# A change to a kernel

A Trainium2 kernel in raw Bass. Each change is traced through the code before it is run; then its result is given, and at the end why.

## The inputs

From the reference program:

~~~python
D_MODEL = 1024
BATCH = 1
SEQ = 512
DEPTH = 2
N_MIXERS = 2
HEAD_DIM = 64
ROPE_THETA = 10000.0
NORM_EPS = 1e-6
Q_BLOCK = 128
NSA_Q_HEADS = D_MODEL // HEAD_DIM
NSA_KV_HEADS = 4
NSA_GROUP = NSA_Q_HEADS // NSA_KV_HEADS
CMP_BLOCK = 32
CMP_STRIDE = 16
CMP_HIDDEN = 4 * HEAD_DIM
SEL_BLOCK = 64
SEL_TOPK = 8
SEL_Q_CHUNK = 32
NSA_WINDOW = 512
NSA_IN = NSA_Q_HEADS * HEAD_DIM + 6 * NSA_KV_HEADS * HEAD_DIM + 3 * NSA_Q_HEADS
SWA_Q_HEADS = D_MODEL // HEAD_DIM
SWA_KV_HEADS = 2
SWA_GROUP = SWA_Q_HEADS // SWA_KV_HEADS
SWA_WINDOW = 128
SWA_IN = SWA_Q_HEADS * HEAD_DIM + 2 * SWA_KV_HEADS * HEAD_DIM
MLP_HIDDEN = 4 * D_MODEL
DEPTH_2 = 1
GRID_W = 64
MEM_LEN = 256
HG_HEADS = 8
HG_DIM = 128
HG_WIDTH = HG_HEADS * HG_DIM
HG_CHUNK = 64
NA_HEADS = 8
NA_DIM = 64
NA_WIDTH = NA_HEADS * NA_DIM
NA_KH = 8
NA_KW = 16
CA_HEADS = 4
CA_DIM = 128
CA_WIDTH = CA_HEADS * CA_DIM
N_BRANCH = 3
D_FF = 2816
CONV_W = 3
EPS = 1e-6
F_FLOOR = 1e-12
MASK_NEG = -1e30
def setup_inputs(seed=0):
    out = dict(first_inputs(seed))
    for name, value in second_inputs(seed + 1).items():
        if name != "x":
            out[name + "_2"] = value
    return out
def setup_inputs(seed=0):
    import zlib
    import numpy as np
    out = dict(_drawn_inputs(seed))
    spreads = {}
    factors = {'nsa_phi_b1': 8.0,
     'nsa_phi_b2': 4.521,
     'swa_sinks': 5.165,
     'norm_mix_2': 8.0,
     'hg_gnorm_2': 8.0,
     'na_rpb_2': 30.488,
     'mem_norm_2': 8.0,
     'norm_ffn_2': 7.258,
     'conv_b_2': 39.517,
     'norm_final_2': 7.889}
    for name, (base, spread) in spreads.items():
        noise = np.random.default_rng([zlib.crc32(name.encode()), seed]).standard_normal(out[name].shape)
        drawn = base * np.exp(spread * noise) if base else spread * noise
        out[name] = __import__('jax').numpy.asarray(drawn.astype(out[name].dtype))
    for name, factor in factors.items():
        out[name] = (out[name] * factor).astype(out[name].dtype)
    return out
~~~

## The kernel

This version passes the check below. Parts that the changes do not touch are left out, as marked.

~~~python
import itertools
from contextlib import ExitStack
import numpy as np
import concourse.bass as bass
# ... lines 5 to 10 stand in the diff
AX = mybir.AxisListType
P = 128
S = 512
D = 1024
NT = S // P
DC = D // P
HD = 64
FFC = 2816 // P
GC = FFC // 2
NCMP = (S - 32) // 16 + 1
EPS = 1e-6
NEG = -1e30
# ... lines 23 to 26 left out
def constant_tables():
    p = np.arange(P)
    parts = {}
    parts["ident"] = np.eye(P)
    parts["ones"] = np.ones((P, P))
    rot = np.zeros((P, P))
    for m in range(P):
        if m % HD < HD // 2:
            rot[m + HD // 2, m] = -1.0
        else:
            rot[m - HD // 2, m] = 1.0
    parts["rot"] = rot
# ... lines 39 to 46 stand in the diff
    for b in range(NT):
        parts[f"cmp{b}"] = np.where(np.arange(NCMP)[None] * 16 + 31 <= b * P + p[:, None], 0.0, NEG)
    parts["cmp_any"] = np.stack([(b * P + p >= 31) * 1.0 for b in range(NT)], 1)
    c = np.arange(64)
    start = np.clip(c - 8, 0, 48)
    col = np.where((c[None] >= start[:, None]) & (c[None] < start[:, None] + 16), 0.0, NEG)
    parts["na_cols"] = np.concatenate([col, col], 0)
    parts["eps"] = np.full((P, 1), EPS)
    parts["half_pi"] = np.full((P, 1), np.pi / 2)
    off, at = {}, 0
# ... lines 57 to 62 stand in the diff
        masks[:, n] = same & ((p[:, None] // h) % 2 != (p[None] // h) % 2)
    return np.concatenate([a.astype(np.float32) for a in parts.values()], 1), off, masks
# ... lines 65 to 71 left out
def build(nc, T, out):
    _, off, _ = constant_tables()
    ctx = ExitStack()
    def sb(name, shape, dt=F32, stack=None):
        return (stack or ctx).enter_context(nc.sbuf_tensor(name, shape, dt))
    sems = {}
    def sem(name):
        if name not in sems:
            sems[name] = ctx.enter_context(nc.semaphore(name))
        return sems[name]
    with ExitStack() as over:
        GATE = sb("GATE", [P, DC, S], F32, over)
    X = sb("X", [P, DC, S])
    x_spill = nc.dram_tensor("x_spill", (P, DC, S), F32, kind="Internal").ap()
# ... lines 86 to 97 stand in the diff
    zeros = sb("zeros", [P, 1])
    cosT = sb("cosT", [P, S])
    sinT = sb("sinT", [P, S])
    tmp = [sb(f"tmp{i}", [P, S]) for i in range(2)]
    with ExitStack() as over:
# ... lines 103 to 108 stand in the diff
    stat = [sb(f"stat_{n}", [P, 8]) for n in ("neg", "four", "sum", "inv")]
# ... lines 110 to 118 left out
    with ExitStack() as over:
        sc = [sb(f"sc{i}", [P, S], F32, over) for i in range(2)]
        pr = [sb(f"pr{i}", [P, S], F32, over) for i in range(4)]
        QS = [sb(f"QS{i}", [P, S], F32R, over) for i in range(2)]
        with ExitStack() as one:
            KS = sb("KS", [P, 2, S], F32, one)
            KW = sb("KW", [P, 2, S], F32, one)
            VS = sb("VS", [P, NT, 2 * P], F32, one)
# ... lines 127 to 134 left out
            BIAS = sb("BIAS", [P, NJ, 64], F32, one)
# ... lines 136 to 142 stand in the diff
        with ExitStack() as one:
# ... lines 144 to 147 left out
        VV = [sb(f"VV{i}", [P, NT, P], F32R, over) for i in range(2)]
# ... lines 149 to 174 left out
    PA = [bank("PA0"), bank("PA1")]
    with ExitStack() as over:
        ACCS = over.enter_context(nc.psum_tensor("ACCS", [P, 2 * S], F32))
    PS = [bank("PS0"), bank("PS1")]
    with ExitStack() as over:
        HTP = over.enter_context(nc.psum_tensor("HTP", [P, 2, S], F32))
    PT = [bank("PT0"), bank("PT1")]
# ... lines 182 to 188 stand in the diff
    panel_ready = sem("panel_ready")
    panel_free = sem("panel_free")
# ... lines 191 to 193 left out
    def sl(n, lo=0, hi=None):
        a, w = off[n]
        return cst[:, a + lo:a + (w if hi is None else hi)]
    ident, ones, rot = sl("ident"), sl("ones"), sl("rot")
    def view(name):
        return T[name].rearrange("(k p) n -> p k n", p=P)
    def panel(w, k0, kc, n0):
        h = (kc + 1) // 2
        return [(lambda r, a=a, b=b: r[:, a:b, :], w[:, k0 + a:k0 + b, bass.ds(n0, P)])
                for a, b in ((0, h), (h, kc))]
    w_nsa, w_nsao, w_swa, w_swao = view("nsa_w_in"), view("nsa_w_out"), view("swa_w_in"), view("swa_w_out")
    w_up = [T["mlp_w_up"][l].rearrange("(k p) n -> p k n", p=P) for l in range(2)]
# ... lines 206 to 208 left out
    w_up2, w_dn2 = view("w_up_2"), view("w_down_2")
    def pair(w, n0, gap):
# ... lines 211 to 223 stand in the diff
    run(2, DC, lambda i: panel(w_nsa, 0, DC, D + 512 + i * P))
    run(2, DC, lambda i: panel(w_nsa, 0, DC, D + 1024 + i * P))
# ... lines 226 to 228 left out
        run(4, DC, lambda i, gp=gp: pair(w_nsa, gp * 512 + i * HD, 256))
    run(1, DC, lambda i: [(lambda r: r[:, 0:4, 0:48], w_nsa[:, 0:4, D + 1536:D + 1584]),
                          (lambda r: r[:, 4:8, 0:48], w_nsa[:, 4:8, D + 1536:D + 1584])])
    OUT0 = {"nsa": count_panels()}
# ... lines 233 to 235 left out
    MLP0 = [count_panels()]
# ... lines 237 to 252 left out
    GATES0 = {}
    def branch_runs(x, n):
        GATES0[x] = count_panels()
# ... lines 256 to 264 left out
    run(4, DC, lambda i: panel(w_in2, 0, DC, 5 * D + 1536 + i * P))
# ... lines 266 to 276 stand in the diff
            for entry in RUNS:
# ... lines 278 to 281 left out
                if isinstance(entry[0], str):
                    if attend:
                        attend(entry[0], [(p + j, (p + j) % 2, k) for j, (k, _) in enumerate(entry[1])])
                    else:
                        for j, (k, loads) in enumerate(entry[1]):
                            emit(e, p + j, (p + j) % 2, k, loads)
# ... lines 288 to 307 stand in the diff
        [(T["ada_b"].rearrange("l (j p) -> (l j) p", p=P), 0)],
# ... lines 309 to 325 left out
    NORM_MIX, MEM_NORM, NORM_FFN, NORM_FINAL, GNORM, COND = 64, 72, 80, 88, 96, 97
# ... lines 327 to 339 left out
        hi, other = QS[h % 2][lo:lo + HD, :], QS[h % 2][HD - lo:P - lo, :]
# ... lines 341 to 343 left out
        hi = dst[0][near, :]
# ... lines 345 to 499 left out
    block = ctx.enter_context(nc.Block())
# ... lines 501 to 512 stand in the diff
    @block.gpsimd
# ... lines 514 to 530 stand in the diff
        c = Counts()
# ... lines 532 to 555 left out
    def _(pe):
# ... lines 557 to 561 left out
        def transposes(srcs, n=P, m=P, bank=None, need=None):
# ... lines 563 to 565 left out
            for b, a in enumerate(srcs):
# ... lines 567 to 588 stand in the diff
            for t in range(part * size, part * size + size):
                if t == 0:
                    if p >= 2:
                        pe.wait_ge(panel_free, p - 1)
# ... lines 593 to 604 left out
        def panel_half(p, half):
# ... lines 606 to 618 left out
            if half == 1:
                mm.then_inc(panel_ready, 1)
                c["panel"] += 1
        def first_pair(x, n):
            p, ready = c["panel"], c["normed"] - DC
            a, b = p % 2, 1 - p % 2
# ... lines 625 to 647 stand in the diff
            b = len(kcs)
            if c["fresh"]:
# ... lines 650 to 662 stand in the diff
            u, r = c["turned"], c["copied"]
# ... lines 664 to 666 left out
            pe.matmul(PT[u % 2][:, :], rot, tmp[r % 2][:, :], start=True, stop=True).then_inc(sem("turned"), 1)
# ... lines 668 to 674 left out
        def project(posts, x, N=S, first=None, between=None):
# ... lines 676 to 689 left out
        def col_sums(n, N=S, bank=PS[0]):
# ... lines 691 to 697 left out
        def row_sums(N=S, bank=PS[0]):
# ... lines 699 to 720 left out
        def spread(N=S, bank=PS[1]):
# ... lines 722 to 730 stand in the diff
        def attention(which):
# ... lines 732 to 802 left out
            else:
# ... lines 804 to 810 stand in the diff
# ... lines 811 to 819 left out
        def column_pairs(n):
            def pair(k):
# ... lines 822 to 825 left out
                if k == DC - 1:
# ... lines 827 to 832 stand in the diff
# ... lines 833 to 889 left out
# ... lines 890 to 896 stand in the diff
        summed_rows()
        norm_phase()
        project([rotate, turn] + [rotate] * 8, H)
# ... lines 900 to 906 stand in the diff
# ... lines 907 to 976 left out
# ... lines 977 to 982 stand in the diff
        c["normed"] += DC
        c["fresh"] = 1
        def turn_out(k):
# ... lines 986 to 992 stand in the diff
# ... lines 993 to 998 left out
    def _(act):
# ... lines 1000 to 1004 left out
        def link(ins):
            c["chain"] += 1
            ins.then_inc(achain, 1)
            act.wait_ge(achain, c["chain"])
        def aux(dst, src, name):
            act.dma_start(dst, src).then_inc(sem(name), 16)
        def squares(src, n, N=S, taken=None):
            for k in range(n):
                r = c["squares"]
                if r >= 2:
                    act.wait_ge(sem("square_used"), r - 1)
                if taken is not None:
                    act.wait_ge(sem("turned_taken"), taken + k + 1)
                if c["x_ready"]:
                    act.wait_ge(sem("x_ready"), c["x_ready"] + k + 1 - DC)
# ... lines 1020 to 1028 stand in the diff
                act.wait_ge(panel_free, p0 + k + 1)
                act.activation(tmp[4 + r % 2][:], src(k), ACT.Square).then_inc(sem("squared"), 1)
# ... lines 1031 to 1033 left out
            act.wait_ge(sem("square_used"), c["squares"])
# ... lines 1035 to 1038 left out
        def inverse_root(sums=PS[0], dst=PS[1], N=S, done="rms"):
            link(act.activation(tmp[3][:, 0:N], sums[:, 0:N], ACT.Ln, bias=sl("eps"), scale=1.0 / D))
            act.activation(dst[:, 0:N], tmp[3][:, 0:N], ACT.Exp, scale=-0.5).then_inc(sem(done), 1)
        def root(N=S, bank=PS[0]):
            act.activation(roots[:, 0:N // P], bank[:, 0:N // P], ACT.Sqrt, bias=sl("eps"), scale=1.0 / D).then_inc(sem("rooted"), 1)
        def scale_hi(dst, n, scale, shift, N=S):
# ... lines 1045 to 1054 left out
        zero_col = zeros[:, 0:1]
        def attention(which, before=None):
# ... lines 1057 to 1115 left out
        def mod_load(m):
            if m >= DC + 2:
                act.wait_ge(sem("mod_acc"), m - 1)
            act.dma_start(AD1[:, m % 2], ada_piece(m)).then_inc(sem(f"mod_loaded{m % 2}"), 16)
# ... lines 1120 to 1125 left out
        def mlp(l):
            if l == 0:
                mod_load(3 * DC)
# ... lines 1129 to 1145 stand in the diff
            act.wait_ge(sem("h_lo"), c["normed"])
        def norm(scale, shift):
            c["x_ready"] += DC
# ... lines 1149 to 1159 stand in the diff
            for src, row in c_tiles[r]:
# ... lines 1161 to 1174 left out
        squares(xs, DC, taken=DC + 4)
# ... lines 1176 to 1218 left out
        phase_end()
# ... lines 1220 to 1226 stand in the diff
        phase_end()
# ... lines 1228 to 1230 left out
        act.wait_ge(sem("rpb_eight"), 16)
# ... lines 1232 to 1238 stand in the diff
        norm(col1(NORM_MIX), None)
        def gate_sigmoid(h, j):
            p = HG0 + 5 * h
            act.wait_ge(panel_ready, p + j + 1)
            if j == 1 and h:
                act.wait_ge(panel_free, p)
# ... lines 1245 to 1331 left out
        for k in range(DC):
            act.wait_ge(sem("merged"), k + 1)
            act.activation(H[0][:, k, :], PA[(GATES0["ca"] + DC + k) % 2][:], ACT.Copy).then_inc(sem("merged_hi"), 1)
            if k + 2 < DC:
# ... lines 1336 to 1346 stand in the diff
        panel_squares(xs, OUT0["ffn"], weigh)
# ... lines 1348 to 1356 left out
    def _(dve):
# ... lines 1358 to 1362 left out
        def link(ins):
            c["chain"] += 1
            ins.then_inc(dchain, 1)
            dve.wait_ge(dchain, c["chain"])
# ... lines 1367 to 1371 left out
        def split_out(dst, k, src, N=S, last=None):
            link(dve.tensor_copy(dst[0][:, k, 0:N], src))
            return dve.tensor_tensor(dst[1][:, k, 0:N], src, dst[0][:, k, 0:N].bitcast(F32), ALU.subtract)
        def panel_here():
# ... lines 1376 to 1381 stand in the diff
            if r >= 2:
                dve.wait_ge(sem("turned"), c["turned"])
            dve.tensor_scalar(tmp[r % 2][:, 0:N], pa[:, 0:N], scale, None, ALU.mult).then_inc(sem("copied"), 1)
# ... lines 1385 to 1393 left out
        def take_blocks(dst, nb=NT, bank=None):
            taken(lambda bank: dve.tensor_copy(dst, bank[:, 0:nb * P].rearrange("p (b n) -> p b n", b=nb)[:, :, 0:dst.shape[-1]]), bank)
        def project(items, N=S, between=None):
# ... lines 1397 to 1412 left out
        def rstd(N=S):
# ... lines 1414 to 1419 left out
        def norm(src, dst, n=DC, N=S, inverse=PS[1]):
            for i in range(n + 1):
                if i < n:
                    r = c["normed"]
                    if r >= 2:
                        dve.wait_ge(sem("h_full"), r - 1)
                    dve.tensor_tensor(tmp[r % 2][:, 0:N], src(i), inverse[:, 0:N], ALU.mult).then_inc(sem("normed"), 1)
                    c["normed"] += 1
# ... lines 1428 to 1434 stand in the diff
            c["rms"] += 1
# ... lines 1436 to 1440 left out
                dve.scalar_tensor_tensor(X[:, k, :], tmp[4 + k % 2][:], coef(k), X[:, k, :], ALU.mult, ALU.add).then_inc(sem("x_ready"), 1)
            c["squares"] += DC
        def add_square():
# ... lines 1444 to 1450 left out
            else:
# ... lines 1452 to 1459 stand in the diff
                else:
                    dve.tensor_tensor(dst[:, k, :], pa[:], dst[:, k, :], ALU.add).then_inc(panel_free, 1)
                if k < DC - 1:
                    add_square()
                if after and k:
                    after(k - 1)
            c["squares"] += 1
            if after:
                after(DC - 1)
        def attention(which, before=None):
# ... lines 1470 to 1545 left out
        def out_split(n):
            for k in range(n):
                c["of"] += 1
                dve.wait_ge(sem("of_hi"), c["of"])
# ... lines 1550 to 1566 stand in the diff
                w = ADA_FIRST[k]
# ... lines 1568 to 1578 left out
        def mod_apply(n):
# ... lines 1580 to 1582 left out
            for t, m in enumerate((1, 2, 4, 5)):
                if m // 2 == g:
                    link(dve.scalar_tensor_tensor(coefA[:, l, t, :], modT[:, l, m * 8:m * 8 + 8], 1.0,
# ... lines 1586 to 1591 stand in the diff
                else:
                    dve.tensor_tensor(Y[:, k, :], pa[:], Y[:, k, :], ALU.add).then_inc(panel_free, 1)
                if k == 0 and g:
                    mod_apply(2 + g)
# ... lines 1596 to 1615 stand in the diff
                    collect_squared(False, Y)
# ... lines 1617 to 1628 left out
        link(dve.tensor_scalar(tmp[1][:], tmp[0][:], sl("inv"), None, ALU.mult))
# ... lines 1630 to 1658 left out
        xs = lambda k: X[:, k, :]
        coef = lambda l, t: (lambda k: coefA[:, l, t, k:k + 1])
        dve.wait_ge(sem("inverse"), 2)
        norm(xs, H, inverse=tmp[2])
# ... lines 1663 to 1697 left out
        phase_end()
# ... lines 1699 to 1708 stand in the diff
        norm(xs, H)
        project([("rope", KS[:, 0, :], 1.0), ("turn", VS[:, :, 0:P], 1.0)] + [("rope", Y[:, k, :], HD ** -0.5) for k in range(8)])
        phase_end()
# ... lines 1712 to 1721 stand in the diff
        norm(xs, H)
        pview = lambda bank: bank[:].rearrange("p (b n) -> p b n", b=NT)
        def take_level(h, lv, r):
# ... lines 1725 to 1728 left out
            if lv == 0:
                ins = dve.tensor_tensor(diag, pview(PS[r % 2]), ident.rearrange("p (a n) -> p a n", a=1).broadcast_to([P, NT, P]), ALU.mult)
# ... lines 1731 to 1782 left out
                    def total(i, t=HTP):
                        return t[:].rearrange("p a (g s n) -> p a g s n", g=g, s=2)[:, :, :, i, 0:1]
# ... lines 1785 to 1833 left out
        for k in range(DC):
            pa = gated(k)
# ... lines 1836 to 1842 left out
        for k in range(DC):
            pa = gated(k)
# ... lines 1845 to 1866 stand in the diff
# ... lines 1867 to 1884 left out
    consts, _, masks = constant_tables()
# ... lines 1886 to 1907 left out
~~~

## The check

Each version is built for the chip and then run in the instruction-level simulator with its race detector on. The run must end, and the outputs must be finite and agree with the reference within bounds. A version can fail by a data race, a semaphore race, a deadlock, NaN or inf, wrong values, a read of memory that it has not written, or a refusal by the build. The simulator fills memory that was never written with NaN and refuses most reads of bytes that still belong to an earlier tile.

## Change 1, to the kernel above

~~~diff
--- before.py
+++ after.py
@@ -5,6 +5,8 @@
 from concourse import mybir
 F32 = mybir.dt.float32
 F32R = mybir.dt.float32r
+F16 = mybir.dt.float16
+BF16 = mybir.dt.bfloat16
 I32 = mybir.dt.int32
 ACT = mybir.ActivationFunctionType
 ALU = mybir.AluOpType
@@ -39,8 +41,7 @@
     inv = (1.0 / (10000.0 ** (np.arange(0, HD, 2) / HD)).astype(np.float32)).astype(np.float32)
     parts["inv"] = inv[p % (HD // 2)][:, None]
     key = np.arange(S)
-    for b in range(NT):
-        parts[f"causal{b}"] = np.where(key[None, :(b + 1) * P] <= b * P + p[:, None], 0.0, NEG)
+    parts["causal"] = np.where(key[None] <= (NT - 1) * P + p[:, None], 0.0, NEG)
     j = np.arange(P)
     parts["band"] = np.concatenate([np.where(j[None] > p[:, None], 0.0, NEG),
                                     np.where(j[None] <= p[:, None], 0.0, NEG)], 1)
@@ -57,6 +58,8 @@
     for n, a in parts.items():
         off[n] = (at, a.shape[1])
         at += a.shape[1]
+    for b in range(NT):
+        off[f"causal{b}"] = (off["causal"][0] + (NT - 1 - b) * P, (b + 1) * P)
     masks = np.zeros((P, 7, P), np.int32)
     for n, h in enumerate(LEVELS[:7]):
         same = p[:, None] // (2 * h) == p[None] // (2 * h)
@@ -86,12 +89,16 @@
     with ExitStack() as over:
         ADAH = sb("ADAH", [P, 4, ADA_N], F32, over)
     with ExitStack() as over:
+        H16 = [sb(f"H16_{i}", [P, DC, S], F16, over) for i in range(2)]
+        WH_mlp = sb("WH_mlp", [P, 2, 2, DC, P], F16, over)
+        RAWX_mlp = sb("RAWX_mlp", [P, 2, DC, P], F32, over)
+    with ExitStack() as over:
         KEPT = [sb(f"KEPT{i}", [P, DC, S], F32, over) for i in range(2)]
     H = [sb(f"H{i}", [P, DC, S], F32R) for i in range(2)]
     Y = sb("Y", [P, DC, S])
     RAW = sb("RAW", [P, 2, GC, P])
     W = [sb(f"W{i}", [P, 2, GC, P], F32R) for i in range(2)]
-    cst = sb("cst", [P, sum(w for _, w in off.values())])
+    cst = sb("cst", [P, constant_tables()[0].shape[1]])
     cols = sb("cols", [P, 4, P])
     modT = sb("modT", [P, 2, 48])
     coefA = sb("coefA", [P, 2, 4, DC])
@@ -103,6 +110,14 @@
         TURN0 = sb("TURN0", [P, 4, S], F32R, over)
     tmp += [sb(f"tmp{i}", [P, S]) for i in range(2, 6)]
     small = sb("small", [P, 16])
+    ones16 = sb("ones16", [P, P], BF16)
+    wsq = sb("wsq", [P, 8])
+    wroot, hroot = sb("w_root", [P, 8], I32), sb("h_root", [P, 1], I32)
+    wscale, winv = (sb(f"w_{n}", [P, 8]) for n in ("scale", "inv"))
+    hbound = sb("hbound", [P, 18])
+    hscale = sb("hscale", [P, 3])
+    hcoef = sb("hcoef", [P, 2, DC])
+    taps = sb("taps", [P, 2, 3])
     sinks = sb("sinks", [P, 2, 16])
     roots = sb("roots", [P, 8])
     peak4, sum4 = (sb(f"{n}4", [P, 2, NT]) for n in ("peak", "sum"))
@@ -136,7 +151,15 @@
     with ExitStack() as over:
         sb("A_lower", [P, DC, S], F32, over)
         HK = sb("hg_K", [P, 2, S], F32, over)
+    with ExitStack() as over:
+        sb("A_whole", [P, 2 * GC * S - DC * P // 2], F32, over)
+        JUNK_mlp = sb("JUNK_mlp", [P, DC, P], BF16, over)
     A = [sb(f"A{i}", [P, GC, S], F32R) for i in range(2)]
+    with ExitStack() as over:
+        WH_ffn = sb("WH_ffn", [P, 2, 2, DC, P], F16, over)
+        JUNK_ffn = sb("JUNK_ffn", [P, DC, P], BF16, over)
+        sb("OT_upper", [P, NT * D - DC * P // 2], F32, over)
+        RAWX_ffn = sb("RAWX_ffn", [P, 2, DC, P], F32, over)
     KM = sb("KM", [P, 4, 256])
     VM = sb("VM", [P, 2, S])
     with ExitStack() as over:
@@ -182,7 +205,7 @@
     with ExitStack() as over:
         ACCO = over.enter_context(nc.psum_tensor("ACCO", [P, 2 * S], F32))
     PO = [bank("PO0"), bank("PO1")]
-    w_loaded = [sem("w_loaded0"), sem("w_loaded1")]
+    w_loaded = [sem(f"w_loaded{i}") for i in range(4)]
     w_hi = sem("w_hi")
     w_hi_used = sem("w_hi_used")
     w_split = sem("w_split")
@@ -211,13 +234,16 @@
         return [(lambda r: r[:, 0:DC, 0:HD], w[:, :, bass.ds(n0, HD)]),
                 (lambda r: r[:, 0:DC, HD:P], w[:, :, bass.ds(n0 + gap, HD)])]
     RUNS = []
-    def run(n, kc, *specs):
+    HALVED = set()
+    def run(n, kc, *specs, half=False):
+        if half:
+            HALVED.update(range(count_panels(), count_panels() + n * len(specs)))
         RUNS.append((n, kc, specs))
     def count_panels():
         return sum(len(e[1]) if isinstance(e[0], str) else e[0] * len(e[2]) for e in RUNS if not isinstance(e, str))
     def mlp_runs(l):
         for g in range(4):
-            run(8, DC, lambda i, g=g: panel(w_up[l], 0, DC, g * D + i * P))
+            run(8, DC, lambda i, g=g: panel(w_up[l], 0, DC, g * D + i * P), half=True)
             run(8, DC, lambda i, g=g: panel(w_dn[l], g * DC, DC, i * P))
     run(8, DC, lambda i: panel(w_kv2, 0, DC, i * P))
     run(4, DC, lambda i: panel(w_nsa, 0, DC, D + i * P))
@@ -266,11 +292,31 @@
     branch_runs("ca", 2)
     OUT0["mix"] = count_panels()
     run(8, DC, lambda i: panel(w_out2, 0, DC, i * P))
+    FFN0 = count_panels()
     for g in range(2):
         run(GC, DC, lambda i, g=g: panel(w_up2, 0, DC, (g * GC + i) * P),
-            lambda i, g=g: panel(w_up2, 0, DC, (FFC + g * GC + i) * P))
+            lambda i, g=g: panel(w_up2, 0, DC, (FFC + g * GC + i) * P), half=True)
         OUT0["ffn"] = count_panels()
         run(8, GC, lambda i, g=g: panel(w_dn2, g * GC, GC, i * P))
+    PANELS = count_panels()
+    HALF = [p in HALVED for p in range(PANELS)]
+    ORDER = [sum(HALF[:p]) for p in range(PANELS)]
+    SLOT = [p % 4 if HALF[p] else p % 2 for p in range(PANELS)]
+    USES = [sum(SLOT[q] == SLOT[p] for q in range(p + 1)) for p in range(PANELS)]
+    PRIOR = [max((q for q in range(p) if SLOT[q] == SLOT[p]), default=None) for p in range(PANELS)]
+    REGION_FREE = {MLP0[0]: OUT0["nsa"] + 1, MLP0[1]: OUT0["swa"] + 1, FFN0: GATES0["ca"] + DC + 1}
+    def halved(p):
+        return p < PANELS and HALF[p]
+    def raw(p):
+        if SLOT[p] < 2:
+            return RAW[:, SLOT[p]]
+        return (RAWX_ffn if p >= FFN0 else RAWX_mlp)[:, SLOT[p] - 2]
+    def limb(p, x):
+        if HALF[p]:
+            return (WH_ffn if p >= FFN0 else WH_mlp)[:, x, p % 2]
+        return W[x][:, p % 2]
+    def col(t, p):
+        return t[:, ORDER[p] % 8:ORDER[p] % 8 + 1]
     def walk(emit, attend=None):
         def go(e):
             p = 0
@@ -288,20 +334,9 @@
                     p += len(entry[1])
                     continue
                 n, kc, specs = entry
-                b = len(specs)
-                kcs = kc if isinstance(kc, tuple) else (kc,) * b
-                u = 1 if b % 2 == 0 else 2
-                loops = n // u if p >= 2 and n // u >= 2 else 0
-                if loops:
-                    with e.Fori(0, loops) as i:
-                        for t in range(u):
-                            for j in range(b):
-                                q = t * b + j
-                                emit(e, i * (u * b) + (p + q), (p + q) % 2, kcs[j], specs[j](i * u + t))
-                    p += loops * u * b
-                for t in range(loops * u, n):
-                    for j in range(b):
-                        emit(e, p, p % 2, kcs[j], specs[j](t))
+                for t in range(n):
+                    for spec in specs:
+                        emit(e, p, p % 2, kc, spec(t))
                         p += 1
         return go
     c_tiles = [tile for tile in (
@@ -501,12 +536,14 @@
     @block.sync
     def _(sp):
         def load(e, p, s, kc, loads):
-            if not isinstance(p, int) or p >= 2:
-                e.wait_ge(w_split, p - 1)
+            if PRIOR[p] is not None:
+                e.wait_ge(w_split, PRIOR[p] + 1)
                 e.sem_inc(sem("load_go"), 1)
+            if p in REGION_FREE:
+                e.wait_ge(panel_ready, REGION_FREE[p])
             for dst, src in loads:
-                e.dma_start(dst(RAW[:, s]), src).then_inc(w_loaded[s], 16)
-            if isinstance(p, int) and p == 1:
+                e.dma_start(dst(raw(p)), src).then_inc(w_loaded[SLOT[p]], 16)
+            if p == 1:
                 for m in range(DC):
                     e.dma_start(ADA_FIRST[m], ada_piece(m)).then_inc(sem(f"ada_first{m}"), 16)
         walk(load)(sp)
@@ -514,17 +551,22 @@
     def _(pool):
         pool.memset(zeros[:], 0.0).then_inc(sem("zeros_set"), 1)
         pool.wait_ge(sem("zeros_set"), 1)
+        pool.memset(ones16[:], 1.0).then_inc(sem("ones16_set"), 1)
         def split_hi(e, p, s, kc):
-            if not isinstance(p, int) or p >= 2:
+            if p >= 2:
                 e.wait_ge(w_hi_used, p - 1)
-            e.wait_ge(w_loaded[s], ((p - s) * 16) + 32 if not isinstance(p, int) else (p // 2 + 1) * 32)
-            e.tensor_tensor(W[0][:, s, 0:kc], RAW[:, s, 0:kc], zeros[:, 0:1].rearrange("p (a b) -> p a b", b=1).broadcast_to([P, kc, P]),
+            if HALF[p]:
+                e.wait_ge(sem("w_scaled"), ORDER[p] + 1)
+            else:
+                e.wait_ge(w_loaded[SLOT[p]], 32 * USES[p])
+            e.tensor_tensor(limb(p, 0)[:, 0:kc], raw(p)[:, 0:kc], zeros[:, 0:1].rearrange("p (a b) -> p a b", b=1).broadcast_to([P, kc, P]),
                             ALU.add).then_inc(w_hi, 1)
         def split_lo(e, p, s, kc):
             e.wait_ge(w_hi, p + 1)
-            if not isinstance(p, int) or p >= 2:
+            if p >= 2:
                 e.wait_ge(panel_ready, p - 1)
-            e.tensor_tensor(W[1][:, s, 0:kc], RAW[:, s, 0:kc], W[0][:, s, 0:kc].bitcast(F32), ALU.subtract).then_inc(w_split, 1)
+            hi = limb(p, 0)[:, 0:kc]
+            e.tensor_tensor(limb(p, 1)[:, 0:kc], raw(p)[:, 0:kc], hi if HALF[p] else hi.bitcast(F32), ALU.subtract).then_inc(w_split, 1)
         def split(e, p, s, kc, loads):
             split_hi(e, p, s, kc)
             split_lo(e, p, s, kc)
@@ -567,22 +609,34 @@
                 mm = pe.transpose((bank or PT[u % 2])[0:n, b * m:b * m + m], a, ident[0:m, 0:m])
             mm.then_inc(sem("turned"), 1)
             c["turned"] += 1
+        def total(p):
+            if halved(p):
+                pe.wait_ge(sem("w_squared"), ORDER[p] + 1)
+                if ORDER[p]:
+                    pe.wait_ge(sem("w_scale"), ORDER[p])
+                pe.matmul(col(PT[0], p), ones16[:], col(wsq, p).bitcast(BF16)[:, 1:2], start=True, stop=True).then_inc(sem("w_total"), 1)
+        def total_bound():
+            c["bound"] += 1
+            pe.wait_ge(sem("h_bound"), c["bound"])
+            pe.matmul(PT[1][:, 0:1], ones, hbound[:, 16:17], start=True, stop=True).then_inc(sem("h_total"), 1)
         def panel_mm(p, s, kc, x, n=S, need=None, between=None):
-            if not isinstance(p, int) or p >= 2:
+            w0, w1 = limb(p, 0), limb(p, 1)
+            if p >= 2:
                 pe.wait_ge(panel_free, p - 1)
             pe.wait_ge(w_hi, p + 1)
             for k in range(kc):
                 hi, lo = x[0][:, k, 0:n], x[1][:, k, 0:n]
                 if need:
                     need(k)
-                pe.matmul(PA[s][:, 0:n], W[0][:, s, k], hi, start=(k == 0), stop=False)
-                mm = pe.matmul(PA[s][:, 0:n], W[0][:, s, k], lo, start=False, stop=False)
+                pe.matmul(PA[s][:, 0:n], w0[:, k], hi, start=(k == 0), stop=False)
+                mm = pe.matmul(PA[s][:, 0:n], w0[:, k], lo, start=False, stop=False)
             mm.then_inc(w_hi_used, 1)
+            total(p + 3)
             pe.wait_ge(w_split, p + 1)
             for k in range(kc):
                 if between:
                     between(k)
-                mm = pe.matmul(PA[s][:, 0:n], W[1][:, s, k], x[0][:, k, 0:n], start=False, stop=(k == kc - 1))
+                mm = pe.matmul(PA[s][:, 0:n], w1[:, k], x[0][:, k, 0:n], start=False, stop=(k == kc - 1))
             mm.then_inc(panel_ready, 1)
         def panel_part(p, part, parts):
             s, size = p % 2, 3 * DC // parts
@@ -625,23 +679,26 @@
             if p >= 2:
                 pe.wait_ge(panel_free, p)
             pe.wait_ge(w_split, p + 2)
+            total(p + 3)
+            w0, w1 = {a: limb(p, 0), b: limb(p + 1, 0)}, {a: limb(p, 1), b: limb(p + 1, 1)}
             for k in range(DC):
                 hi, lo, last = x[0][:, k, 0:n], x[1][:, k, 0:n], k == DC - 1
                 pe.wait_ge(sem("h_hi"), ready + k + 1)
                 for s in (a, b):
-                    pe.matmul(PA[s][:, 0:n], W[0][:, s, k], hi, start=(k == 0), stop=False)
+                    pe.matmul(PA[s][:, 0:n], w0[s][:, k], hi, start=(k == 0), stop=False)
                 if not last:
-                    pe.matmul(PA[a][:, 0:n], W[1][:, a, k], hi, start=False, stop=False)
+                    pe.matmul(PA[a][:, 0:n], w1[a][:, k], hi, start=False, stop=False)
                 pe.wait_ge(sem("h_lo"), ready + k + 1)
                 for s in (a, b):
-                    mm = pe.matmul(PA[s][:, 0:n], W[0][:, s, k], lo, start=False, stop=False)
+                    mm = pe.matmul(PA[s][:, 0:n], w0[s][:, k], lo, start=False, stop=False)
                     if last:
                         mm.then_inc(w_hi_used, 1)
                     if last and s == a:
-                        pe.matmul(PA[a][:, 0:n], W[1][:, a, k], hi, start=False, stop=True).then_inc(panel_ready, 1)
+                        pe.matmul(PA[a][:, 0:n], w1[a][:, k], hi, start=False, stop=True).then_inc(panel_ready, 1)
             for k in range(DC):
-                mm = pe.matmul(PA[b][:, 0:n], W[1][:, b, k], x[0][:, k, 0:n], start=False, stop=(k == DC - 1))
+                mm = pe.matmul(PA[b][:, 0:n], w1[b][:, k], x[0][:, k, 0:n], start=False, stop=(k == DC - 1))
             mm.then_inc(panel_ready, 1)
+            total(p + 4)
             c["fresh"] = 0
             c["panel"] += 2
         def panels(n, kcs, x, N=S, between=None):
@@ -650,13 +707,7 @@
                 first_pair(x, N)
                 n -= 2
             p = c["panel"]
-            body = b if b % 2 == 0 else 2 * b
-            loops = n // body if p >= 2 and n // body >= 2 else 0
-            if loops:
-                with pe.Fori(0, loops) as i:
-                    for q in range(body):
-                        panel_mm(i * body + (p + q), (p + q) % 2, kcs[q % b][0], kcs[q % b][1] or x, N)
-            for q in range(loops * body, n):
+            for q in range(n):
                 panel_mm(p + q, (p + q) % 2, kcs[q % b][0], kcs[q % b][1] or x, N, between=between)
             c["panel"] += n
         def rotate():
@@ -722,9 +773,11 @@
             c["spread"] += 1
             pe.wait_ge(sem("diagonal"), c["spread"])
             pe.matmul(bank[:, 0:N], ones, tmp[3][:, 0:N], start=True, stop=True).then_inc(sem("spread"), 1)
-        def out_panels(kc):
+        def out_panels(kc, bound=False):
             p, n = c["panel"], c["of"]
             panel_mm(p, p % 2, kc, A, need=lambda k: pe.wait_ge(sem("of_lo"), n + k + 1))
+            if bound:
+                total_bound()
             c["panel"] += 1
             c["of"] += kc
             panels(7, [(kc, None)], A)
@@ -804,7 +857,7 @@
                 c["pt_lo"] += n
         def mlp(ada=False):
             for g in range(4):
-                panels(8, [(DC, None)], H)
+                panels(8, [(DC, None)], H16)
                 p = c["panel"]
                 panel_mm(p, p % 2, DC, A, need=lambda k: pe.wait_ge(panel_free, p - 8 + k + 1),
                          between=column_pairs(2 + g) if ada and g else None)
@@ -827,6 +880,7 @@
                     mm.then_inc(sem("mod_cols"), 1)
             return pair
         pe.wait_ge(sem("consts_loaded"), 16)
+        pe.wait_ge(sem("ones16_set"), 1)
         pe.wait_ge(sem("loaded_rows"), 16 * sum(len(t) for t in c_tiles))
         for r in range(4):
             transposes([KM[0:c_rows[r], r, 0:P]], m=c_rows[r])
@@ -890,7 +944,7 @@
         phase_end()
         attention("nsa")
         phase_end()
-        out_panels(DC)
+        out_panels(DC, True)
         summed_rows()
         norm_phase()
         mlp(True)
@@ -900,7 +954,7 @@
         phase_end()
         attention("swa")
         phase_end()
-        out_panels(DC)
+        out_panels(DC, True)
         summed_rows()
         norm_phase()
         mlp()
@@ -977,6 +1031,7 @@
         out_panels(4)
         p = c["panel"]
         panel_mm(p, p % 2, DC, H, need=lambda k: pe.wait_ge(panel_free, p - 8 + k + 1))
+        total_bound()
         c["panel"] += 1
         panels(7, [(DC, None)], H)
         summed_rows()
@@ -986,7 +1041,7 @@
             pe.wait_ge(sem("weighted"), k + 1)
             transposes([Y[:, k, b * P:b * P + P] for b in range(NT)])
         for g in range(2):
-            panels(2 * GC, [(DC, None)], H)
+            panels(2 * GC, [(DC, None)], H16)
             for k in range(DC):
                 p = c["panel"]
                 panel_mm(p, p % 2, GC, A, need=(lambda i: pe.wait_ge(sem("inner"), g * GC + i + 1)) if k == 0 else None)
@@ -1020,9 +1075,22 @@
                 act.activation(tmp[r % 2][:, 0:N], src(k), ACT.Square).then_inc(sem("squared"), 1)
                 c["squares"] += 1
             act.wait_ge(sem("square_used"), c["squares"])
+        def tick(p):
+            if halved(p + 4):
+                q = p + 4
+                act.wait_ge(w_loaded[SLOT[q]], 32 * USES[q])
+                if ORDER[q]:
+                    act.wait_ge(sem("w_squared"), ORDER[q])
+                act.activation((JUNK_ffn if q >= FFN0 else JUNK_mlp)[:], raw(q)[:, 0:DC], ACT.Square, scale=2.0 ** -15,
+                               accum_out=col(wsq, q)).then_inc(sem("w_squared"), 1)
+            if halved(p + 3):
+                q = p + 3
+                act.wait_ge(sem("w_scale"), ORDER[q] + 1)
+                act.activation(raw(q)[:, 0:DC], raw(q)[:, 0:DC], ACT.Identity, bias=zero_col, scale=col(wscale, q)).then_inc(sem("w_scaled"), 1)
         def panel_squares(src, p0, weigh=None):
             act.preload_act_table_set("sqrt_and_others" if weigh else "natural_log_exp_and_others")
             for k in range(DC):
+                tick(p0 + k)
                 r = c["squares"]
                 if r >= 2:
                     act.wait_ge(sem("square_used"), r - 1)
@@ -1129,17 +1197,19 @@
                 mod_load(3 * DC + 1)
             for g in range(4):
                 p0, n0 = MLP0[l] + 16 * g, 8 * (4 * l + g)
-                with act.Fori(0, 4) as i:
-                    for q in range(2):
-                        s = (p0 + q) % 2
-                        hi = A[0][:, bass.ds(i * 2 + q, 1), :].rearrange("p a n -> p (a n)")
-                        act.wait_ge(panel_ready, i * 2 + (p0 + q + 1))
-                        act.activation(tmp[q][:], PA[s][:], ACT.Relu).then_inc(sem("mlp_relu"), 1)
-                        act.wait_ge(sem("mlp_relu"), i * 2 + (n0 + q + 1))
-                        act.activation(hi, tmp[q][:], ACT.Square).then_inc(sem("mlp_hi"), 1)
+                for i in range(8):
+                    p = p0 + i
+                    tick(p)
+                    act.wait_ge(panel_ready, p + 1)
+                    act.activation(tmp[i % 2][:], PA[p % 2][:], ACT.Relu, scale=col(winv, p)).then_inc(sem("mlp_relu"), 1)
+                    act.wait_ge(sem("mlp_relu"), n0 + i + 1)
+                    act.activation(A[0][:, i, :], tmp[i % 2][:], ACT.Square).then_inc(sem("mlp_hi"), 1)
+                for k in range(8):
+                    if g < 3:
+                        tick(p0 + 8 + k)
+                    if l == 0 and g < 3 and DC * (3 + g) + 2 + k < 6 * DC:
+                        mod_load(DC * (3 + g) + 2 + k)
                 if l == 0 and g < 3:
-                    for m in range(DC * (3 + g) + 2, min(DC * (4 + g) + 2, 6 * DC)):
-                        mod_load(m)
                     mod_copy(3 + g)
         def apply(scale, shift, dst=H, N=S):
             scale_hi(dst, DC, scale, shift, N)
@@ -1149,11 +1219,21 @@
             squares(xs, DC)
             inverse_root()
             apply(scale, shift)
+        def half_norm():
+            c["x_ready"] += DC
+            squares(xs, DC)
+            inverse_root()
+            half_apply()
+        def half_apply():
+            c["bound"] += 1
+            act.wait_ge(sem("h_scaled"), c["bound"])
+            apply(hcol(0), hcol(1), H16)
         xs = lambda k: X[:, k, :]
         ys = lambda k: Y[:, k, :]
         coef = lambda l, t: (lambda k: coefA[:, l, t, k:k + 1])
         mod = lambda l, t: (lambda k: modT[:, l, t * 8 + k:t * 8 + k + 1])
         col1 = lambda a: (lambda k: cols[:, 1, a + k:a + k + 1])
+        hcol = lambda a: (lambda k: hcoef[:, a, k:k + 1])
         aux(cst[:], T["consts"], "consts_loaded")
         aux(tmp[5][:].bitcast(I32), T["positions"][0:1, :].broadcast_to([P, S]), "positions_loaded")
         for r in range(4):
@@ -1220,7 +1300,7 @@
         out_split(8)
         aux(T["rpb_rows"][:, 0:8], T["rpb"].rearrange("h (j o) w -> (h j) o w", o=1).broadcast_to([8 * 15, 8, RPB_W]), "rpb_eight")
         panel_squares(ys, OUT0["nsa"])
-        norm(coef(0, 2), mod(0, 3))
+        half_norm()
         mlp(0)
         panel_squares(ys, MLP0[0] + 56)
         norm(coef(1, 0), mod(1, 0))
@@ -1232,7 +1312,7 @@
         aux(T["rpb_rows"][:, 8:64].rearrange("r (m o) w -> r m (o w)", o=8),
             T["rpb_rows"][:, 0:8].rearrange("r (m o) w -> r m (o w)", m=1).broadcast_to([8 * 15, 7, 8 * RPB_W]), "rpb_repeated")
         panel_squares(ys, OUT0["swa"])
-        norm(coef(1, 2), mod(1, 3))
+        half_norm()
         aux(lmask[:], T["lmask"], "lmask_loaded")
         mlp(1)
         panel_squares(ys, MLP0[1] + 56)
@@ -1336,11 +1416,17 @@
                 open_gate(k + 2)
         act.dma_start(X[:], x_spill).then_inc(sem("x_back"), 16)
         panel_squares(xs, OUT0["mix"])
-        apply(col1(NORM_FFN), None)
+        half_apply()
         for g in range(2):
+            p0 = FFN0 + g * (2 * GC + DC)
             for k in range(GC):
+                tick(p0 + 2 * k)
                 act.wait_ge(sem("conv_a"), g * GC + k + 1)
                 act.activation(tmp[2 + k % 2][:], tmp[k % 2][:], ACT.Gelu_apprx_tanh).then_inc(sem("gelu"), 1)
+                tick(p0 + 2 * k + 1)
+            if g == 0:
+                for k in range(DC):
+                    tick(p0 + 2 * GC + k)
         def weigh(k):
             act.activation(Y[:, k, :], X[:, k, :], ACT.Identity, bias=zero_col, scale=cols[:, 1, NORM_FINAL + k:NORM_FINAL + k + 1]).then_inc(sem("weighted"), 1)
         act.wait_ge(sem("inner"), 2 * GC)
@@ -1376,6 +1462,32 @@
             dve.wait_ge(panel_ready, c["panel"] + 1)
             c["panel"] += 1
             return PA[(c["panel"] - 1) % 2]
+        def half_root(half, of):
+            link(dve.tensor_scalar(half, of.bitcast(I32), 24, None, ALU.logical_shift_right))
+        def tick(p):
+            if halved(p + 3):
+                q = p + 3
+                dve.wait_ge(sem("w_total"), ORDER[q] + 1)
+                half_root(col(wroot, q), col(PT[0], q))
+                link(dve.tensor_scalar(col(winv, q).bitcast(I32), col(wroot, q), hscale[:, 2:3], 2.0 ** 23, ALU.add, ALU.mult))
+                dve.tensor_scalar(col(wscale, q).bitcast(I32), col(wroot, q), 189.0, -(2.0 ** 23), ALU.subtract, ALU.mult).then_inc(sem("w_scale"), 1)
+        def bound(A, B):
+            link(dve.scalar_tensor_tensor(hbound[:, 0:8], A, 2.0 * 33.0 ** 2 * 2.0 ** -30, A, ALU.mult, ALU.mult))
+            if B is not None:
+                link(dve.scalar_tensor_tensor(hbound[:, 8:16], B, 2.0 * 2.0 ** -30, B, ALU.mult, ALU.mult))
+                link(dve.tensor_tensor(hbound[:, 0:8], hbound[:, 0:8], hbound[:, 8:16], ALU.add))
+            dve.tensor_reduce(hbound[:, 16:17], hbound[:, 0:8], AX.X, ALU.max).then_inc(sem("h_bound"), 1)
+        def bounded(A, B):
+            c["bound"] += 1
+            dve.wait_ge(sem("h_total"), c["bound"])
+            half_root(hroot[:], PT[1][:, 0:1])
+            link(dve.tensor_scalar(hscale[:, 1:2].bitcast(I32), hroot[:], 189.0, -(2.0 ** 23), ALU.subtract, ALU.mult))
+            link(dve.tensor_scalar(hscale[:, 2:3], hroot[:], 3.0, None, ALU.add))
+            link(dve.tensor_scalar(hcoef[:, 0, :], A, hscale[:, 1:2], None, ALU.mult))
+            if B is None:
+                dve.tensor_scalar(hcoef[:, 1, :], A, 0.0, None, ALU.mult).then_inc(sem("h_scaled"), 1)
+            else:
+                dve.tensor_scalar(hcoef[:, 1, :], B, hscale[:, 1:2], None, ALU.mult).then_inc(sem("h_scaled"), 1)
         def copy_panel(scale, N=S):
             pa = panel_here()
             r = c["copied"]
@@ -1428,7 +1540,8 @@
                 if i >= 1:
                     r = c["h_lo"]
                     dve.wait_ge(sem("h_full"), r + 1)
-                    dve.tensor_tensor(dst[1][:, i - 1, 0:N], tmp[4 + r % 2][:, 0:N], dst[0][:, i - 1, 0:N].bitcast(F32),
+                    hi = dst[0][:, i - 1, 0:N]
+                    dve.tensor_tensor(dst[1][:, i - 1, 0:N], tmp[4 + r % 2][:, 0:N], hi if dst is H16 else hi.bitcast(F32),
                                       ALU.subtract).then_inc(sem("h_lo"), 1)
                     c["h_lo"] += 1
         def inverse_here():
@@ -1452,8 +1565,11 @@
                 ins = dve.tensor_tensor(PS[1][:] if k < DC - 2 else tmp[2][:], PS[1][:], x[:], ALU.add)
             ins.then_inc(sem("square_used"), 1)
             c["squares"] += 1
-        def collect_squared(first, dst, after=None):
+        def collect_squared(first, dst, after=None, limits=None):
             for k in range(DC):
+                if limits and k == 2:
+                    bounded(*limits)
+                tick(c["panel"])
                 pa = panel_here()
                 if first:
                     dve.tensor_copy(dst[:, k, :], pa[:]).then_inc(panel_free, 1)
@@ -1550,17 +1666,13 @@
                 dve.tensor_tensor(A[1][:, k, :], OF[:, k, :], A[0][:, k, :].bitcast(F32), ALU.subtract).then_inc(sem("of_lo"), 1)
         def collect(n, first, into=None):
             dst = Y if into is None else into
-            p0 = c["panel"]
-            with dve.Fori(0, n // 2) as i:
-                for q in range(2):
-                    s = (p0 + q) % 2
-                    d = dst[:, bass.ds(i * 2 + q, 1), :].rearrange("p a n -> p (a n)")
-                    dve.wait_ge(panel_ready, i * 2 + (p0 + q + 1))
-                    if first:
-                        dve.tensor_copy(d, PA[s][:]).then_inc(panel_free, 1)
-                    else:
-                        dve.tensor_tensor(d, PA[s][:], d, ALU.add).then_inc(panel_free, 1)
-            c["panel"] += n
+            for k in range(n):
+                tick(c["panel"])
+                pa = panel_here()
+                if first:
+                    dve.tensor_copy(dst[:, k, :], pa[:]).then_inc(panel_free, 1)
+                else:
+                    dve.tensor_tensor(dst[:, k, :], pa[:], dst[:, k, :], ALU.add).then_inc(panel_free, 1)
         def mod_step(m):
             n, k = m // DC, m % DC
             if n == 0:
@@ -1586,6 +1698,7 @@
                                                   cols[:, 1, (l * 4 + t) * 8:(l * 4 + t) * 8 + 8], ALU.add, ALU.mult))
         def collect_ada(g):
             for k in range(DC):
+                tick(c["panel"])
                 pa = panel_here()
                 if g == 0:
                     dve.tensor_copy(Y[:, k, :], pa[:]).then_inc(panel_free, 1)
@@ -1596,20 +1709,17 @@
                 mod_step((3 + g) * DC + k)
         def mlp(ada=False):
             for g in range(4):
-                p0, n0 = c["panel"], c["mlp"]
-                with dve.Fori(0, 4) as i:
-                    for q in range(2):
-                        s = (p0 + q) % 2
-                        hi = A[0][:, bass.ds(i * 2 + q, 1), :].rearrange("p a n -> p (a n)")
-                        lo = A[1][:, bass.ds(i * 2 + q, 1), :].rearrange("p a n -> p (a n)")
-                        n = i * 2 + (n0 + q + 1)
-                        dve.wait_ge(sem("mlp_relu"), n)
-                        dve.scalar_tensor_tensor(PA[s][:], PA[s][:], 0.0, tmp[q][:], ALU.max, ALU.mult).then_inc(sem("mlp_square"), 1)
-                        dve.wait_ge(sem("mlp_square"), n)
-                        dve.wait_ge(sem("mlp_hi"), n)
-                        dve.tensor_tensor(lo, PA[s][:], hi.bitcast(F32), ALU.subtract).then_inc(panel_free, 1)
-                c["panel"] += 8
-                c["mlp"] += 8
+                for i in range(8):
+                    p = c["panel"]
+                    tick(p)
+                    pa, n = PA[p % 2], c["mlp"] + 1
+                    dve.wait_ge(sem("mlp_relu"), n)
+                    dve.scalar_tensor_tensor(pa[:], pa[:], col(winv, p), tmp[i % 2][:], ALU.mult, ALU.mult).then_inc(sem("mlp_square"), 1)
+                    dve.wait_ge(sem("mlp_square"), n)
+                    dve.wait_ge(sem("mlp_hi"), n)
+                    dve.tensor_tensor(A[1][:, i, :], pa[:], A[0][:, i, :].bitcast(F32), ALU.subtract).then_inc(panel_free, 1)
+                    c["panel"] += 1
+                    c["mlp"] += 1
                 if g == 3:
                     if ada:
                         mod_apply(5)
@@ -1699,10 +1809,12 @@
         attention("nsa")
         phase_end()
         out_split(8)
-        collect_squared(True, Y)
+        limits = (coefA[:, 0, 2, :], modT[:, 0, 24:32])
+        bound(*limits)
+        collect_squared(True, Y, limits=limits)
         residual(coef(0, 1))
         inverse_here()
-        norm(xs, H)
+        norm(xs, H16)
         mlp(True)
         residual(coef(0, 3))
         inverse_here()
@@ -1712,10 +1824,12 @@
         attention("swa")
         phase_end()
         out_split(8)
-        collect_squared(True, Y)
+        limits = (coefA[:, 1, 2, :], modT[:, 1, 24:32])
+        bound(*limits)
+        collect_squared(True, Y, limits=limits)
         residual(coef(1, 1))
         inverse_here()
-        norm(xs, H)
+        norm(xs, H16)
         mlp()
         residual(coef(1, 3))
         inverse_here()
@@ -1845,22 +1959,27 @@
             dve.tensor_tensor(pa[:], pa[:], Y[:, k, :], ALU.add).then_inc(sem("merged"), 1)
             dve.wait_ge(sem("merged_hi"), k + 1)
             dve.tensor_tensor(H[1][:, k, :], pa[:], H[0][:, k, :].bitcast(F32), ALU.subtract).then_inc(panel_free, 1)
+        limits = (cols[:, 1, NORM_FFN:NORM_FFN + DC], None)
+        bound(*limits)
         dve.wait_ge(sem("x_back"), 16)
-        collect_squared(False, X)
+        collect_squared(False, X, limits=limits)
         inverse_here()
-        norm(xs, H)
+        norm(xs, H16)
         for g in range(2):
-            def conv(pa, dst, ch):
-                w0, w1 = cols[:, 2, ch:ch + 1], cols[:, 2, 44 + ch:45 + ch]
-                w2, b = cols[:, 3, ch:ch + 1], cols[:, 3, 44 + ch:45 + ch]
-                link(dve.tensor_scalar(dst[:], pa[:], w1, b, ALU.mult, ALU.add))
-                link(dve.scalar_tensor_tensor(dst[:, 1:S], pa[:, 0:S - 1], w0, dst[:, 1:S], ALU.mult, ALU.add))
-                link(dve.scalar_tensor_tensor(dst[:, 0:S - 1], pa[:, 1:S], w2, dst[:, 0:S - 1], ALU.mult, ALU.add))
+            def conv(dst, ch, x):
+                p, w = c["panel"], taps[:, x]
+                tick(p)
+                link(dve.tensor_scalar(w[:, 0:2], cols[:, 2, ch:ch + 45:44], col(winv, p), None, ALU.mult))
+                link(dve.tensor_scalar(w[:, 2:3], cols[:, 3, ch:ch + 1], col(winv, p), None, ALU.mult))
+                pa, b = panel_here(), cols[:, 3, 44 + ch:45 + ch]
+                link(dve.tensor_scalar(dst[:], pa[:], w[:, 1:2], b, ALU.mult, ALU.add))
+                link(dve.scalar_tensor_tensor(dst[:, 1:S], pa[:, 0:S - 1], w[:, 0:1], dst[:, 1:S], ALU.mult, ALU.add))
+                link(dve.scalar_tensor_tensor(dst[:, 0:S - 1], pa[:, 1:S], w[:, 2:3], dst[:, 0:S - 1], ALU.mult, ALU.add))
                 dve.nop().then_inc(panel_free, 1)
             for k in range(GC):
-                conv(panel_here(), tmp[k % 2], g * GC + k)
+                conv(tmp[k % 2], g * GC + k, 0)
                 dve.nop().then_inc(sem("conv_a"), 1)
-                conv(panel_here(), tmp[4], FFC + g * GC + k)
+                conv(tmp[4], FFC + g * GC + k, 1)
                 dve.wait_ge(sem("gelu"), g * GC + k + 1)
                 link(dve.tensor_tensor(tmp[5][:], tmp[4][:], tmp[2 + k % 2][:], ALU.mult))
                 split_out(A, k, tmp[5][:]).then_inc(sem("inner"), 1)
~~~

### Trace

1. Hunks in order.
- `F16`, `BF16` names.
- Four `causal{b}` tables become one `causal`; `off[f"causal{b}"]` are windows into it; `cst` is sized from the table.
- Overlays `H16`, `WH_mlp`, `RAWX_mlp`; new `ones16`, `wsq`, `wroot`, `wscale`, `winv`, `hbound`, `hscale`, `hcoef`, `taps`; overlays `JUNK_mlp`, `WH_ffn`, `JUNK_ffn`, `RAWX_ffn`.
- `w_loaded` grows to four; `HALF`, `ORDER`, `SLOT`, `USES`, `PRIOR`, `REGION_FREE`; `walk` loses its `Fori`.
- SP `load`: waits by `PRIOR`, `REGION_FREE`. Pool: `ones16`, waits on `w_scaled`.
- PE: `total` writes `PT[0]` columns, `total_bound` writes `PT[1][:, 0:1]`.
- ACT: `tick` (`w_squared`, `w_scaled`), `half_norm`, `half_apply`, unrolled `mlp`.
- DVE: `half_root`, `tick`, `bound`, `bounded`, unrolled `collect` and `mlp`, `conv` with `taps`.

2. Causal windows. Window b starts at column (3-b)*128, so key k meets k + (3-b)*128 <= 384 + p, which is k <= b*128 + p. Its end is (3-b)*128 + (b+1)*128 = 512, inside the table.

3. SBUF overlays. `H16` 16384 + `WH_mlp` 8192 + `RAWX_mlp` 8192 = 32768 bytes, equal to `KEPT` and the two `H`; `RAWX_mlp` covers chunks 4 to 7 of `H[1]`. `A_whole` is 10752 floats, so `JUNK_mlp` is the last 2048 bytes of `A[1]` (chunk 10), unused by the 8-chunk MLP. The ffn overlay takes 8192 + 2048 + 14336 + 8192 = 32768 bytes after `A`; its partners lie in left-out lines. `cst` shrinks by 3072 bytes, the new tensors add under 1 KiB.

4. First load into `RAWX_mlp`. Is the load ordered after PE's last read of `H[1]`? `REGION_FREE[MLP0[0]] = OUT0["nsa"] + 1` waits for the first out panel, which reads `A`; matmuls complete in program order, so all `H` reads are done. The wait sits at p = MLP0[0], ahead of every later halved load in SP's queue. For `MLP0[1]` the same holds with `OUT0["swa"]`.

5. Cycle test, m = MLP0[0] = OUT0 + 8. ACT `tick(m-4)` squares panel m after its load. If m%4 < 2, `PRIOR[m]` = m-2, so the load needs `w_split >= m-1`, whose `split_lo(m-2)` needs `panel_ready >= m-3`, panel m-4. `panel_mm(m-4)` waits `panel_free >= m-5`, given by DVE for panel m-6; `total(m-1)` is not halved. No ACT work after `tick(m-4)` is needed. `panel_mm(m-3)` calls `total(m)`, waiting `w_squared >= 1`. DVE `tick(m-3)` waits `w_total >= 1`, then ACT `tick(m-3)` scales. The chain moves forward.

6. Phase start. PE calls `total(m+3)` and `total(m+4)` in `first_pair`; DVE has ticked through m-1 (q = m+2) in `collect_squared`, ACT squared through m+3 in `panel_squares`. `total(m+3)` needs `w_scale >= 3`, met. `total(m+4)` needs `w_squared >= 5` from ACT `tick(m)`, whose load needs `w_split >= m+1`, already waited at `w_split, p + 2`. Last trip g = 3: `panel_squares(ys, MLP0 + 56)` ticks non-halved panels and emits nothing. In the ffn, `collect` ticks the eight down panels for g = 0, matching ACT's `tick(p0 + 2*GC + k)`.

7. `PT[0]` bank. PE's write for q waits `w_scale >= ORDER[q]`, incremented after DVE's linked read for q-1. DVE's read waits `w_total`. `PT[1]` write and `bounded` read are ordered by `h_total`. Conflicts with `transposes` in `turn_out` depend on left-out lines.

8. Column reuse, period 8 in `ORDER`. `winv` for q is rewritten at DVE `tick(q'-3)`, q' eight halved panels later; in the ffn q' = q+8, after DVE's linked reads at q. In the MLP q' = q+16; ACT's Relu read is ordered through `mlp_relu`. `wsq` rewrite: ACT has waited `w_scale` of a later panel, which follows `total(q)`. `JUNK` writes are chained by `w_squared >= ORDER[q]`.

9. `hscale[:, 2:3]` is written in `bounded` at k = 2; the first DVE tick that reads it is k = 5 (OUT0 + 5 + 3 = m). `hcoef[:, 0]` is linked before `hcoef[:, 1]` increments `h_scaled`, which `half_apply` waits on. The next rewrite follows `h_lo` of the earlier norm.

10. Scales. With T = sum(w²)·2^-30, biased exponent E, r = E>>1 (shift by 24). `wscale` has exponent field 189 - r, value 2^(62-r); sqrt(T) < 2^(r-62.5), so |w|·scale < 2^15·2^-0.5 ≈ 23170, finite in fp16. The activation scale is 2^(62-rh) likewise. `winv` field r + rh + 3 gives 2^(r+rh-124), the exact inverse. Products with 2^23 stay below 2^31 and are exact in fp32. The bound holds: a normalised element is at most sqrt(1024) = 32 < 33, and (a+b)² <= 2a² + 2b². Reading the high half of `wsq` truncates by under 2^-7, inside the margin.

11. MLP and conv values. Before: max(pa,0)·relu. After: pa·winv·relu(winv·pa), equal to relu² for winv > 0. `cols[:, 2, ch:ch+45:44]` picks ch and 44+ch, that is w0 and w1; ch reaches 43, column 87. The bias is unscaled, correctly.

12. Operand legality of `half_root`. `link(dve.tensor_scalar(half, of.bitcast(I32), 24, None, ALU.logical_shift_right))` reads PSUM as int32 and writes int32 SBUF: same dtype on both sides, one PSUM input. The Trainium skill page "DVE: scalar operands, raw-bit mode, write accounting and state across instructions" states that logical shifts are exact in bit-vector mode and that two pointer scalars must share a dtype; the `winv` line has one pointer scalar (fp32) and an immediate.

13. The moving operand `col(wsq, p).bitcast(BF16)[:, 1:2]` starts 2 bytes past a word, a multiple of its element size, as the skill page "SBUF — State Buffer" requires. Both operands are bf16, output fp32 to PSUM. `total_bound` is fp32 by fp32. `accum_out` is fp32; Pool touches only SBUF. On bf16 elementwise output with an accumulator the Trainium skill allows the combination.

14. Neighbours on DVE. `bound` ends in an unlinked reduce guarded by `h_bound`; `wroot` is linked before both reads. `taps[:, x]` rewrite follows three linked reads. Removed `Fori` bodies keep their waits: `panel_ready`, `mlp_relu`, `mlp_square`, `mlp_hi`. `mod_load` now interleaves with ticks: load m waits `mod_acc >= m-1`, from DVE step k-2 or earlier of `collect_ada`, whose tick needs only ACT squares issued one k earlier.

15. In-place scaling of `raw(q)`: it follows the square via `w_squared` → `w_total` → `w_scale`, and precedes Pool via `w_scaled`. The reload waits `w_split >= PRIOR + 1`. RAW slots 0 and 1 share `USES` between both kinds of panel, 32 per load.

16. Weighing. No printed line yields a certain fault. The riskiest new accesses are PE's write to `col(PT[0], p)`, closed by `pe.wait_ge(sem("w_scale"), ORDER[p])`, and the loads into the `RAWX` overlays, closed by `REGION_FREE`. Residual risk lies in `PT` and ffn-overlay sharing with left-out code (a race), then a build refusal. The version is expected to pass.

Verdict before the run: it passes the check (chance of passing: 60 in 100).

### Result

The version passed the check.

## Why change 1 passed

A near version failed with a data race:

~~~text
RaceCondition: Single-core race (core 0)
WRITE(JUNK_mlp) without proper synchronization with prior op WRITE(JUNK_mlp) which is Activation instruction #481, but this WRITE is only synchronized with Activation instructions through #480.
Prior Instruction I-19340 : ACT Activation wait:S[w_loaded1]>=608 out=[dt.bfloat16@JUNK_mlp_set:[[1024, 128], [1, 1024]], dt.float32@wsq_set:[[8, 128], [1, 1]]] in=[dt.float32@RAW_set+1408:[[2816, 128], [1, 1024]], 0, 0.000030517578125, 0] func=ActivationFunctionType.Square  update:S[w_squared]++1
[cut]
~~~

From that version to this one:

~~~diff
--- before.py
+++ after.py
@@ -613,4 +613,6 @@
             if halved(p):
                 pe.wait_ge(sem("w_squared"), ORDER[p] + 1)
+                if ORDER[p]:
+                    pe.wait_ge(sem("w_scale"), ORDER[p])
                 pe.matmul(col(PT[0], p), ones16[:], col(wsq, p).bitcast(BF16)[:, 1:2], start=True, stop=True).then_inc(sem("w_total"), 1)
         def total_bound():
@@ -1078,4 +1080,6 @@
                 q = p + 4
                 act.wait_ge(w_loaded[SLOT[q]], 32 * USES[q])
+                if ORDER[q]:
+                    act.wait_ge(sem("w_squared"), ORDER[q])
                 act.activation((JUNK_ffn if q >= FFN0 else JUNK_mlp)[:], raw(q)[:, 0:DC], ACT.Square, scale=2.0 ** -15,
                                accum_out=col(wsq, q)).then_inc(sem("w_squared"), 1)
~~~

The version holds because every write to `JUNK_mlp` waits for the one before it. Each halved MLP panel's `ACT.Square` dumps its elementwise output into the same 2048 bytes per partition; the ffn panels use `JUNK_ffn` in the same way. `act.wait_ge(sem("w_squared"), ORDER[q])` holds the square of panel q until all `ORDER[q]` earlier squares have incremented `w_squared` on completion.

The near version lacked that wait. With m = `MLP0[0]`, `tick(m-4)` squares panel m and `tick(m-3)` squares m+1 before it reaches its `w_scale` wait. Within a run of halved panels, the `w_scale` waits of earlier ticks cover squares only up to two panels back. The message shows this gap: the write is synchronized "through #480", while the prior write is #481.

The prior instruction I-19340 reads `RAW_set+1408`, which is slot 1 (11·128 floats), after `w_loaded1>=608` (32·19). It is likely the square of panel m; the message does not print the later instruction.

The deciding rule comes from the message: two writes to the same bytes by ScalarE activations need a wait or an explicit drain between them, even on one engine's queue. The Trainium skill page "PSUM — Partial Sum Buffer" calls ScalarE's queue strict FIFO, and the checker does not accept that as ordering. No printed line reads `JUNK_mlp`, so harm on a chip from this pair is not run and not shown.

The trace in hindsight. Step 8 decided it: "`JUNK` writes are chained by `w_squared >= ORDER[q]`". Step 16 left that access out of its ranking. The near version also lacked the `w_scale` wait in `total`, which step 16 names, but its message reports only the `JUNK_mlp` pair, so no run isolates either of the two accesses called riskiest.

Step 14 is false in "DVE step k-2 or earlier". Load m = 8(3+g)+2+k waits `mod_acc >= m-1`. At one increment per step (left-out lines), that is step m-2 = 8(3+g)+k, so step k. No cycle follows.

Step 3 is false in part: "its partners lie in left-out lines". `KM` and `VM` are printed, and their 4096 + 4096 bytes match `WH_ffn`'s 8192.

Steps 4, 7 and 14 rested on left-out lines. The pass settles the `PT`, overlay and build doubts for the check only.

To carry over. When a change adds a scratch output that repeated instructions on one engine overwrite, such as the unused result of an activation with `accum_out`, check that each write waits on the previous write's completion semaphore. Test the first two trips of the pipeline, and check that any other wait relied on covers the immediately preceding write.
